# A change to a kernel

A Trainium2 kernel in Tile. Each change is traced through the code before it is run; then its result is given, and at the end why.

## The inputs

From the reference program:

~~~python
D_MODEL = 1024
BATCH = 1
SEQ = 1024
DEPTH = 1
GRID_W = 64
CTX_LEN = 256
D_MIX = D_MODEL
D_SSM = D_MIX // 2
SSM_HEADDIM = 64
SSM_HEADS = D_SSM // SSM_HEADDIM
SSM_STATE = 128
SSM_GROUPS = 2
SSM_CONV = 5
SSD_CHUNK = 128
XBC_DIM = D_SSM + 2 * SSM_GROUPS * SSM_STATE
D_CONV = D_MIX - D_SSM
CONV_WIDTH = 31
IN_COLS = D_SSM + XBC_DIM + 2 * SSM_HEADS + 2 * D_CONV
PEER_HEADS = 8
PEER_KEY_DIM = 256
N_KEYS = 128
N_EXPERTS = N_KEYS * N_KEYS
PEER_TOPK = 16
PEER_BLOCK = 128
EPS = 1e-6
kernel_name = "hymba_ssd_conformer_peer_dit_layer"
_first_inputs = setup_inputs
~~~

The reference program's inputs, by name, type and shape:

~~~text
x: float32 [1, 1024, 1024]
c: float32 [1, 1024]
ctx: float32 [1, 256, 1024]
c_ctx: float32 [1024]
ada_w: float32 [1, 1024, 6144]
ada_b: float32 [1, 6144]
norm1_w: float32 [1, 1024]
norm2_w: float32 [1, 1024]
w_in: float32 [1, 1024, 2576]
ssm_conv_w: float32 [1, 5, 1024]
ssm_conv_b: float32 [1, 1024]
ssm_dt_bias: float32 [1, 2, 8]
ssm_a_log: float32 [1, 2, 8]
ssm_d: float32 [1, 8]
ssm_norm_w: float32 [1, 512]
cfm_conv_w: float32 [1, 31, 512]
cfm_conv_b: float32 [1, 512]
cfm_ln_w: float32 [1, 512]
cfm_ln_b: float32 [1, 512]
w_out: float32 [1, 1024, 1024]
peer_wq: float32 [1, 1024, 2048]
peer_subkeys: float32 [1, 8, 2, 128, 128]
peer_u: float32 [1, 16384, 1024]
peer_v: float32 [1, 16384, 1024]
final_norm_w: float32 [1024]
~~~

## The kernel

This version passes the check below. Parts that the changes do not touch are left out, as marked.

~~~python
import math
from contextlib import ExitStack
import concourse.bass as bass
import concourse.tile as tile
from concourse import mybir
from concourse._compat import with_exitstack
F32 = mybir.dt.float32
F32R = mybir.dt.float32r
BF16 = mybir.dt.bfloat16
I32 = mybir.dt.int32
U32 = mybir.dt.uint32
AF = mybir.ActivationFunctionType
OP = mybir.AluOpType
PSUM = bass.MemoryType.PSUM
DRAM = bass.MemoryType.DRAM
P = 128
D = 1024
KD = D // P
T = 1024
NT = T // P
TC = 256
NTC = TC // P
TA = T + TC
NZ = NT + NTC
GW = 64
ROWS = T // GW
NH = 8
HD = 64
K5 = 5
K31 = 31
NEXP = 16384
# ... lines 32 to 37 stand in the diff
    nc.scalar.activation(hi, src, AF.Copy)
    (eng or nc.vector).scalar_tensor_tensor(lo, src, 1.0, hi.bitcast(F32), op0=OP.mult, op1=OP.subtract)
def mm3(nc, out, a, b, n, start=True, stop=True):
    for t, (i, j) in enumerate(((1, 0), (0, 1), (0, 0))):
        for k in range(n):
            nc.tensor.matmul(out, a(k)[i], b(k)[j], start=start and t == 0 and k == 0,
                             stop=stop and t == 2 and k == n - 1)
@with_exitstack
def layer_kernel(ctx, tc, A, dbg=None):
    nc = tc.nc
    dbg = dbg or (lambda name, ap: None)
    glob = ctx.enter_context(tc.tile_pool(name="glob", bufs=1))
    small = ctx.enter_context(tc.tile_pool(name="small", bufs=2))
    dram = ctx.enter_context(tc.tile_pool(name="dram", bufs=1, space=DRAM))
    cst = glob.tile([P, 5, P], F32, name="cst")
    nc.sync.dma_start(cst, A["consts"])
    ident, upper, lower, lt_s, gt_s = (cst[:, i] for i in range(5))
    ones = glob.tile([P, P], F32, name="ones")
    nc.vector.memset(ones, 1.0)
    epsc = glob.tile([P, 1], F32, name="epsc")
    nc.vector.memset(epsc, EPS)
    def rsqrt(dst, src, scale, shape, name):
        v = small.tile(shape, F32, name=name + "v")
        s = small.tile(shape, F32, name=name + "s")
        nc.vector.tensor_scalar(v, src, scale, EPS, op0=OP.mult, op1=OP.add)
        nc.scalar.activation(s, v, AF.Sqrt)
        nc.vector.reciprocal(s, s)
        q = small.tile(shape, F32, name=name + "q")
        nc.vector.tensor_tensor(q, s, s, op=OP.mult)
        nc.vector.tensor_tensor(q, q, v, op=OP.mult)
        nc.vector.tensor_scalar(q, q, -0.5, 1.5, op0=OP.mult, op1=OP.add)
        nc.vector.tensor_tensor(dst, q, s, op=OP.mult)
# ... lines 70 to 75 stand in the diff
    zs = mixp.tile([P, 4, T], F32, name="zs")
    xsT = mixp.tile([P, 4, TA + 4], F32, name="xsT")
    bc_st = ExitStack()
    bcT = bc_st.enter_context(tc.tile_pool(name="bcp", bufs=1)).tile([P, 4, TA + 4], F32, name="bcT")
    dt = mixp.tile([P, NZ, 16], F32, name="dt")
    inp = ExitStack()
    h1p = inp.enter_context(tc.tile_pool(name="h1p", bufs=1))
    psA = inp.enter_context(tc.tile_pool(name="psA", bufs=3, space=PSUM))
    h1h = h1p.tile([P, KD, TA], F32R, name="h1h")
    h1l = h1p.tile([P, KD, TA], F32R, name="h1l")
    with ExitStack() as st:
        lp = st.enter_context(tc.tile_pool(name="lp", bufs=3))
        lp1 = st.enter_context(tc.tile_pool(name="lp1", bufs=1))
        psB = st.enter_context(tc.tile_pool(name="psB", bufs=2, space=PSUM))
        cc = lp1.tile([P, KD, 2], F32, name="cc")
        nc.sync.dma_start(cc, A["cc"])
        sc = glob.tile([P, KD, 2], F32, name="sc")
        nc.scalar.activation(sc, cc, AF.Silu)
        adab = lp1.tile([P, 48], F32, name="adab")
        nc.sync.dma_start(adab, A["ada_b_c"])
        n1c = lp1.tile([P, KD], F32, name="n1c")
        nc.sync.dma_start(n1c, A["norm1_w_c"])
        n2c = glob.tile([P, KD], F32, name="n2c")
        nc.sync.dma_start(n2c, A["norm2_w_c"])
        ada = A["ada_w"].rearrange("(k p) n -> p k n", p=P)
        pm = psB.tile([P, 16, 2], F32, name="pm")
        for j4 in range(8):
            w = lp.tile([P, KD, 256], F32, name="ld")
            nc.sync.dma_start(w, ada[:, :, j4 * 256:(j4 + 1) * 256])
            for j in range(2):
                for k in range(KD):
                    nc.tensor.matmul(pm[:, j4 * 2 + j, :], w[:, k, j * P:(j + 1) * P], sc[:, k, :],
                                     start=k == 0, stop=k == KD - 1)
        modc = lp1.tile([P, 16, 2], F32, name="modc")
        nc.vector.tensor_tensor(modc, pm, adab[:, :16, None].to_broadcast([P, 16, 2]), op=OP.add)
        s1 = lp1.tile([P, KD, 2], F32, name="s1")
        nc.vector.tensor_scalar(s1, modc[:, 8:16], 1.0, None, op0=OP.add)
        nc.vector.tensor_tensor(s1, s1, n1c[:, :, None].to_broadcast([P, KD, 2]), op=OP.mult)
        ss = lp1.tile([P, NZ], F32, name="ss")
        for i in range(NZ):
            xt = lp.tile([P, D], F32, name="ld")
            src = A["x"] if i < NT else A["ctx"]
            o = (i if i < NT else i - NT) * P
            nc.sync.dma_start(xt, src[o:o + P, :])
            nc.scalar.activation(xt, xt, AF.Square, accum_out=ss[:, i:i + 1])
        r1 = lp1.tile([P, NZ], F32, name="r1")
        rsqrt(r1, ss, 1.0 / D, [P, NZ], "r1")
        prb = psA.tile([P, D], F32, name="pa")
        prc = psB.tile([P, TC], F32, name="pm")
        for i in range(NT):
            nc.tensor.matmul(prb[:, i * P:(i + 1) * P], r1[:, i:i + 1].to_broadcast([P, P]), ident, start=True, stop=True)
# ... lines 127 to 142 left out
    with ExitStack() as st:
        wp = st.enter_context(tc.tile_pool(name="wp", bufs=2))
        cp = st.enter_context(tc.tile_pool(name="cp", bufs=3))
# ... lines 146 to 157 left out
        def project(chunk, ctx_too, out, out_c):
            w = wp.tile([P, KD, P], F32, name="w")
            nc.sync.dma_start(w, A["w_in_t"][chunk])
            wh = wp.tile([P, KD, P], F32R, name="wh")
            wl = wp.tile([P, KD, P], F32R, name="wl")
            hi_lo(nc, wh, wl, w)
            for half in range(2):
                sl = slice(half * 512, half * 512 + 512)
                mm3(nc, out[:, sl], lambda k: (wh[:, k], wl[:, k]), lambda k: (h1h[:, k, sl], h1l[:, k, sl]), KD)
            if ctx_too:
                sl = slice(T, TA)
                mm3(nc, out_c, lambda k: (wh[:, k], wl[:, k]), lambda k: (h1h[:, k, sl], h1l[:, k, sl]), KD)
        for i in range(4):
            pv = psA.tile([P, T], F32, name="pa")
            project(12 + i, False, pv, None)
            pg = psA.tile([P, T], F32, name="pa")
# ... lines 174 to 179 left out
            acc = cfm[:, i].rearrange("p (r c) -> p r c", c=GW)
            half = K31 // 2
            nc.vector.tensor_scalar(cfm[:, i], uf, cw31[:, i, half:half + 1], cb31[:, i:i + 1], op0=OP.mult, op1=OP.add)
            n = GW if i < 2 else ROWS
            for o in range(-half, half + 1):
                if o == 0 or abs(o) >= n:
                    continue
                dst, src = slice(max(0, -o), n - max(0, o)), slice(max(0, o), n + min(0, o))
# ... lines 188 to 193 left out
            pz = psA.tile([P, T], F32, name="pa")
            project(i, False, pz, None)
            nc.scalar.activation(zs[:, i], pz, AF.Silu)
        pd = psA.tile([P, T], F32, name="pa")
# ... lines 198 to 211 left out
        nc.scalar.activation(e, e, AF.Exp, scale=-1.0)
# ... lines 213 to 218 left out
        nc.vector.tensor_tensor(dt, dt, w, op=OP.add)
        nc.vector.tensor_scalar(u, e, 1.0 / 3, -0.5, op0=OP.mult, op1=OP.add)
        nc.vector.tensor_tensor(u, u, e, op=OP.mult)
        nc.vector.scalar_tensor_tensor(u, u, 1.0, e, op0=OP.add, op1=OP.mult)
        nc.vector.tensor_tensor(u, u, dt, op=OP.subtract)
        nc.vector.scalar_tensor_tensor(u, e, 0.01, u, op0=OP.is_lt, op1=OP.mult)
        nc.vector.tensor_tensor(dt, dt, u, op=OP.add)
        nc.vector.scalar_tensor_tensor(dt, v, 0.0, dt, op0=OP.max, op1=OP.add)
        dbg("dt", dt)
        for i in (4, 5, 6, 7, 0, 1, 2, 3):
            px = psA.tile([P, T], F32, name="pa")
# ... lines 230 to 236 left out
            nc.scalar.activation(xp[:, 2:T + 2], px, AF.Copy)
            if i < 6:
                nc.scalar.activation(xp[:, T + 6:T + 6 + TC], pxc, AF.Copy)
            dst = (xsT[:, i] if i < 4 else bcT[:, i - 4])[:, :n]
            nc.vector.tensor_scalar(dst, xp[:, :n], cw5[:, i, 0:1], None, op0=OP.mult)
            for k in range(1, K5):
                nc.vector.scalar_tensor_tensor(dst, xp[:, k:k + n], cw5[:, i, k:k + 1], dst, op0=OP.mult, op1=OP.add)
            nc.scalar.activation(dst, dst, AF.Silu, bias=cb5[:, i:i + 1])
        dbg("cv", cfm)
        mean_w = c1.tile([P, P], F32, name="mean_w")
        nc.vector.memset(mean_w, 1.0 / 512)
        pmn = psA.tile([P, T], F32, name="pa")
        for half in range(2):
            sl = slice(half * 512, half * 512 + 512)
            for i in range(4):
                nc.tensor.matmul(pmn[:, sl], mean_w, cfm[:, i, sl], start=i == 0, stop=i == 3)
        for i in range(4):
            nc.vector.tensor_tensor(cfm[:, i], cfm[:, i], pmn, op=OP.subtract)
        pvr = psA.tile([P, T], F32, name="pa")
        sqs = []
        for i in range(4):
            sq = cp.tile([P, T], F32, name="t")
            nc.scalar.activation(sq, cfm[:, i], AF.Square)
            for half in range(2):
                sl = slice(half * 512, half * 512 + 512)
                nc.tensor.matmul(pvr[:, sl], mean_w, sq[:, sl], start=i == 0, stop=i == 3)
        rs = cp.tile([P, T], F32, name="t")
        nc.scalar.activation(rs, pvr, AF.Sqrt, bias=epsc)
        nc.vector.reciprocal(rs, rs)
        for i in range(4):
            nc.vector.tensor_tensor(cfm[:, i], cfm[:, i], rs, op=OP.mult)
            nc.scalar.activation(cfm[:, i], cfm[:, i], AF.Silu, bias=lnb[:, i:i + 1], scale=lnw[:, i:i + 1])
        dbg("cfm", cfm)
        dbg("xsT", xsT)
# ... lines 271 to 278 stand in the diff
        return slice(z * P, z * P + P) if z < NT else slice(T + 4 + (z - NT) * P, T + 4 + (z - NT) * P + P)
    with ExitStack() as st:
        s1p = st.enter_context(tc.tile_pool(name="s1p", bufs=1))
        s2p = st.enter_context(tc.tile_pool(name="s2p", bufs=2))
        psS = st.enter_context(tc.tile_pool(name="psS", bufs=2, space=PSUM))
        psG = st.enter_context(tc.tile_pool(name="psG", bufs=1, space=PSUM))
        an = s1p.tile([P, 16], F32, name="an")
        nc.sync.dma_start(an, A["a_log"].partition_broadcast(P))
        nc.scalar.activation(an, an, AF.Exp)
        nc.vector.tensor_scalar(an, an, -1.0, None, op0=OP.mult)
        dcol = s1p.tile([P, 4], F32, name="dcol")
        nc.sync.dma_start(dcol, A["ssm_d_c"])
# ... lines 291 to 294 left out
        nc.vector.tensor_tensor(dta, dt, an[:, None].to_broadcast([P, NZ, 16]), op=OP.mult)
        wgt = s1p.tile([P, 2, NZ, 8], F32, name="wgt")
        pw = psS.tile([P, 2, NZ, 8], F32, name="ps")
        nc.tensor.matmul(pw[:, 0], gt_s, dta[:, :, 0:8], start=True, stop=True)
        nc.tensor.matmul(pw[:, 1], lt_s, dta[:, :, 8:16], start=True, stop=True)
        nc.scalar.activation(wgt, pw, AF.Exp)
# ... lines 301 to 303 left out
        pt = psS.tile([P, NZ, 16], F32, name="ps")
        nc.tensor.matmul(pt, ones, dta, start=True, stop=True)
        nc.scalar.activation(tot, pt, AF.Exp)
        xn, bn = {}, {}
        for z in list(range(NT, NZ)) + list(range(NT)):
            ctxz = z >= NT
            xn[z] = (s2p if ctxz else s1p).tile([P, 512], F32, name="xnc" if ctxz else f"xn{z}")
            bn[z] = (s2p if ctxz else s1p).tile([P, 256], F32, name="bnc" if ctxz else f"bn{z}")
            px = psS.tile([P, 4, P], F32, name="ps")
            for i in range(4):
                nc.tensor.transpose(px[:, i], xsT[:, i, cols(z)], ident)
            nc.scalar.activation(xn[z], px.rearrange("p a b -> p (a b)"), AF.Copy)
            pb = psS.tile([P, 2, P], F32, name="ps")
            for g in range(2):
                nc.tensor.transpose(pb[:, g], BT[:, g, cols(z)], ident)
            nc.scalar.activation(bn[z], pb.rearrange("p a b -> p (a b)"), AF.Copy)
        def state(z, d, h):
            xw = s2p.tile([P, NH, HD], F32, name="xw")
            nc.gpsimd.tensor_tensor(xw, xn[z].rearrange("p (h c) -> p h c", c=HD),
                                    wgt[:, d, z, :, None].to_broadcast([P, NH, HD]), op=OP.mult)
            ps = psS.tile([P, 512], F32, name="ps")
            for g in range(2):
                nc.tensor.matmul(ps[:, g * 256:g * 256 + 256], bn[z][:, g * P:g * P + P],
                                 xw[:, 4 * g:4 * g + 4].rearrange("p h c -> p (h c)"), start=True, stop=True)
            new = s1p.tile([P, 512], F32, name=f"hb{z}") if d == 1 else s2p.tile([P, 512], F32, name="hf")
            if h is None:
                nc.vector.tensor_copy(new, ps)
# ... lines 331 to 340 left out
        for i in range(4):
            nc.scalar.activation(y[:, i], y[:, i], AF.Copy, scale=dcol[:, i:i + 1])
        for z in range(NT - 1, 0, -1):
            hb[z - 1] = state(z, 1, hb[z])
        for z in range(NT):
            sl = slice(z * P, z * P + P)
            pf = s2p.tile([P, NH, P], F32, name="pf")
            pb = s2p.tile([P, NH, P], F32, name="pb")
            for d, (buf, tri) in enumerate(((pf, upper), (pb, lower))):
                nc.gpsimd.tensor_tensor(buf, tri[:, None].to_broadcast([P, NH, P]),
                                        dt[:, z, d * 8:d * 8 + 8, None].to_broadcast([P, NH, P]), op=OP.mult)
            psg = psG.tile([P, NH, P], F32, name="psg")
            for h in range(NH):
                nc.tensor.matmul(psg[:, h], ltA[:, h], pf[:, h], start=True, stop=False)
                nc.tensor.matmul(psg[:, h], ltA[:, 8 + h], pb[:, h], start=False, stop=True)
            em = s2p.tile([P, NH, P], F32, name="em", bufs=1)
            nc.scalar.activation(em, psg, AF.Exp)
            nc.vector.tensor_tensor(pf, pf, pb, op=OP.add)
            nc.vector.tensor_tensor(em, em, pf, op=OP.mult)
            pcb = psG.tile([P, 2, P], F32, name="pcb")
            for g in range(2):
                nc.tensor.matmul(pcb[:, g], BT[:, g, sl], CT[:, g, sl], start=True, stop=True)
            for g in range(2):
                nc.vector.tensor_tensor(em[:, 4 * g:4 * g + 4], em[:, 4 * g:4 * g + 4],
                                        pcb[:, g:g + 1].to_broadcast([P, 4, P]), op=OP.mult)
            pdg = psG.tile([P, 4, P], F32, name="pdg")
            for h in range(NH):
                nc.tensor.matmul(pdg[(h % 2) * HD:(h % 2) * HD + HD, h // 2], xn[z][:, h * HD:h * HD + HD], em[:, h],
                                 start=True, stop=True)
            nc.vector.tensor_tensor(y[:, :, sl], y[:, :, sl], pdg, op=OP.add)
            dtx = s2p.tile([P, 16, HD], F32, name="dtx", bufs=1)
            nc.scalar.activation(dtx, dta[:, z, :, None].to_broadcast([P, 16, HD]), AF.Copy)
            for d, (hs, tri) in enumerate(((hf, upper), (hb[z], lower))):
                pde = psS.tile([P, 4, P], F32, name="ps")
# ... lines 375 to 378 left out
                nc.scalar.activation(de, pde, AF.Exp)
                pof = psS.tile([P, 4, P], F32, name="ps")
                for q in range(4):
                    nc.tensor.matmul(pof[:, q], hs[:, q * P:q * P + P], CT[:, q // 2, sl], start=True, stop=True)
                nc.vector.tensor_tensor(de, de, pof, op=OP.mult)
                nc.vector.tensor_tensor(y[:, :, sl], y[:, :, sl], de, op=OP.add)
            if z + 1 < NT:
                hf = state(z, 0, hf)
        lpr = st.enter_context(tc.tile_pool(name="lpr", bufs=2))
        for j in range(32):
            w = lpr.tile([P, KD, P], F32, name="ld")
            cs = slice(2048 + j * P, 2048 + (j + 1) * P)
            nc.sync.dma_start(w, ada[:, :, cs])
            ab = lpr.tile([P, P], F32, name="adab_r")
            nc.sync.dma_start(ab, A["ada_b"][cs].partition_broadcast(P))
# ... lines 394 to 408 stand in the diff
            sk = lpr.tile([P, P], F32, name="sk")
            nc.sync.dma_start(sk, A["skT"][g])
            for k4 in range(2):
                pm = psS.tile([P, 4, P], F32, name="ps")
                for a in range(4):
                    k = k4 * 4 + a
                    nc.tensor.matmul(pm[:, a], wq[:, k * P:(k + 1) * P], sk, start=True, stop=True)
                ms = lpr.tile([P, 4, P], F32, name="ms")
                nc.scalar.activation(ms, pm, AF.Copy)
# ... lines 418 to 425 stand in the diff
        psO = st.enter_context(tc.tile_pool(name="psO", bufs=2, space=PSUM))
        psN = st.enter_context(tc.tile_pool(name="psN", bufs=2, space=PSUM))
        woh = op1.tile([P, KD, D], F32R, name="woh")
        wol = op1.tile([P, KD, D], F32R, name="wol")
        for k in range(KD):
            w = op2.tile([P, D], F32, name="wo")
            nc.sync.dma_start(w, A["w_out"][k * P:(k + 1) * P, :])
            hi_lo(nc, woh[:, k], wol[:, k], w)
        nw = op1.tile([P, 4], F32, name="nw")
        nc.sync.dma_start(nw, A["ssm_norm_w_c"])
        for z in range(NT):
            sl = slice(z * P, z * P + P)
            xr = op2.tile([P, D], F32, name="xr")
            nc.sync.dma_start(xr, A["x"][sl, :])
            cath = op2.tile([P, KD, P], F32R, name="cath")
            catl = op2.tile([P, KD, P], F32R, name="catl")
            hi_lo(nc, cath[:, 4:], catl[:, 4:], cfm[:, :, sl])
            g = y[:, :, sl]
            nc.vector.tensor_tensor(g, g, zs[:, :, sl], op=OP.mult)
            sq = op2.tile([P, 4, P], F32, name="sq")
            nc.scalar.activation(sq, g, AF.Square)
            pss = psN.tile([P, 2], F32, name="pss")
            for i in range(4):
                nc.tensor.matmul(pss[:, i // 2:i // 2 + 1], sq[:, i], ones[:, 0:1], start=i % 2 == 0, stop=i % 2 == 1)
            rg = op2.tile([P, 2], F32, name="rg")
# ... lines 451 to 456 stand in the diff
                for q, (k0, k1) in enumerate(((4, 8), (0, 2), (2, 4))):
                    p = psO.tile([P, 512], F32, name=f"po{q}")
# ... lines 459 to 618 stand in the diff
    c = np.ascontiguousarray
    def col(a, n):
        return c(a.reshape(n, P).T)
    w_in = i["w_in"][0]
    order = np.concatenate([np.arange(0, 1536), np.arange(1552, 2576)])
    wt = np.zeros((21, P, KD, P), np.float32)
    wt[:20] = w_in[:, order].reshape(KD, P, 20, P).transpose(2, 1, 0, 3)
    wt[20, :, :, :16] = w_in[:, 1536:1552].reshape(KD, P, 16).transpose(1, 0, 2)
    tri = np.arange(P)
    consts = np.stack([np.eye(P), tri[:, None] <= tri[None], tri[:, None] >= tri[None], tri[:, None] < tri[None],
# ... lines 629 to 635 stand in the diff
        "norm1_w_c": col(i["norm1_w"][0], KD), "norm2_w_c": col(i["norm2_w"][0], KD), "norm2_w": i["norm2_w"][0],
        "w_in_t": wt,
        "ssm_conv_w_c": c(i["ssm_conv_w"][0].reshape(K5, 8, P).transpose(2, 1, 0)),
        "ssm_conv_b_c": col(i["ssm_conv_b"][0], 8),
        "dt_bias": c(i["ssm_dt_bias"][0].reshape(16)), "a_log": c(i["ssm_a_log"][0].reshape(16)),
        "ssm_d_c": c(np.repeat(i["ssm_d"][0], HD).reshape(4, P).T),
        "ssm_norm_w_c": col(i["ssm_norm_w"][0], 4),
        "cfm_conv_w_c": c(i["cfm_conv_w"][0].reshape(K31, 4, P).transpose(2, 1, 0)),
        "cfm_vec_c": c(np.stack([i["cfm_conv_b"][0], i["cfm_ln_w"][0], i["cfm_ln_b"][0]]).reshape(3, 4, P).transpose(2, 0, 1)),
# ... lines 645 to 651 stand in the diff
    import numpy as _np
    import concourse.bacc as _bacc
    from concourse.bass_utils import run_bass_kernel_spmd as _run
    nc = _bacc.Bacc("TRN2", target_bir_lowering=False, num_devices=1)
    arrays, aps = {}, {}
    for name, a in layout(inputs).items():
        a = _np.ascontiguousarray(a)
        arrays[f"in_{name}_dram"] = a
        aps[name] = nc.dram_tensor(f"in_{name}_dram", a.shape, mybir.dt.from_np(a.dtype), kind="ExternalInput").ap()
    aps["out"] = nc.dram_tensor("out_0_dram", (T, D), F32, kind="ExternalOutput").ap()
    with tile.TileContext(nc) as tc:
        layer_kernel(tc, aps)
    r = _run(nc, [arrays], core_ids=[0])
    return r.results[0]["out_0_dram"].reshape(1, T, D)
~~~

## The check

Each version is built for the chip and then run in the instruction-level simulator with its race detector on. The run must end, and the outputs must be finite and agree with the reference within bounds. A version can fail by a data race, a semaphore race, a deadlock, NaN or inf, wrong values, a read of memory that it has not written, or a refusal by the build. The simulator fills memory that was never written with NaN and refuses most reads of bytes that still belong to an earlier tile. Tile gives a tile its slot at its first write; tiles of one tag take their slots in the order in which the code first writes them, while other ready work may be reordered; a deadlock over slots is found when the kernel is built.

## Change 1, to the kernel above

~~~diff
--- before.py
+++ after.py
@@ -32,6 +32,10 @@
 TOPK = 16
 EPS = 1e-6
 NEG = -3.0e38
+ND = 5
+TD = ND * P
+TH = TD // 2
+GE = 8
 STAIR = [(i, TOPK // (i + 1)) for i in range(TOPK)]
 NCAND = sum(n for _, n in STAIR)
 def hi_lo(nc, hi, lo, src, eng=None):
@@ -70,6 +74,10 @@
     s2c = glob.tile([P, KD], F32, name="s2c")
     b2c = glob.tile([P, KD], F32, name="b2c")
     m_dram = dram.tile([D, 2048], F32, name="m_dram")
+    row_dram = dram.tile([3, D], F32, name="row_dram")
+    x1_dram = dram.tile([T, D], F32, name="x1_dram")
+    h2_dram = dram.tile([P, KD, TD], F32, name="h2_dram")
+    g_dram = dram.tile([ND, P, P, P], F32, name="g_dram")
     mix = ExitStack()
     mixp = mix.enter_context(tc.tile_pool(name="mixp", bufs=1))
     cfm = mixp.tile([P, 4, T], F32, name="cfm")
@@ -271,8 +279,7 @@
         dbg("bcT", bcT[:, 0:2])
         dbg("cT", bcT[:, 2:4, :T])
     inp.close()
-    rows = ctx.enter_context(tc.tile_pool(name="rows", bufs=1, side="right"))
-    modr = rows.tile([P, 4, D], F32, name="modr")
+    gater = mixp.tile([P, D], F32, name="gater")
     y = xsT[:, :, :T]
     BT, CT = bcT[:, 0:2], bcT[:, 2:4]
     def cols(z):
@@ -394,15 +401,17 @@
             pr = psS.tile([P, P], F32, name="ps")
             for k in range(KD):
                 nc.tensor.matmul(pr, sc[:, k, 0:1].to_broadcast([P, P]), w[:, k, :], start=k == 0, stop=k == KD - 1)
-            nc.vector.tensor_tensor(modr[:, j // 8, (j % 8) * P:(j % 8) * P + P], pr, ab, op=OP.add)
-        s2t = lpr.tile([P, P], F32, name="s2t")
-        for k in range(KD):
-            for row, dst in ((1, b2c), (2, s2c)):
-                nc.vector.scalar_tensor_tensor(s2t, modr[:, row, k * P:(k + 1) * P], 1.0, ident, op0=OP.mult,
-                                               op1=OP.mult, accum_out=dst[:, k:k + 1])
+            row, k = j // KD, j % KD
+            mr = gater[:, k * P:(k + 1) * P] if row == 0 else lpr.tile([P, P], F32, name="mr")
+            nc.vector.tensor_tensor(mr, pr, ab, op=OP.add)
+            if row:
+                nc.sync.dma_start(row_dram[row - 1:row, k * P:(k + 1) * P], mr[0:1])
+            if row in (1, 2):
+                s2t = lpr.tile([P, P], F32, name="s2t")
+                nc.vector.scalar_tensor_tensor(s2t, mr, 1.0, ident, op0=OP.mult, op1=OP.mult,
+                                               accum_out=(b2c if row == 1 else s2c)[:, k:k + 1])
         nc.vector.tensor_scalar(s2c, s2c, 1.0, None, op0=OP.add)
         nc.vector.tensor_tensor(s2c, s2c, n2c, op=OP.mult)
-        dbg("modr", modr)
         for g in range(16):
             wq = lpr.tile([P, D], F32, name="ld")
             nc.sync.dma_start(wq, A["wqT"][g * P:(g + 1) * P, :])
@@ -418,8 +427,13 @@
                 nc.sync.dma_start(m_dram.rearrange("(k p) n -> p k n", p=P)[:, k4 * 4:k4 * 4 + 4, g * P:(g + 1) * P], ms)
         dbg("y", y)
     bc_st.close()
-    late = ctx.enter_context(tc.tile_pool(name="late", bufs=1, side="right"))
-    x1 = late.tile([P, NT, D], F32, name="x1")
+    tops = ctx.enter_context(tc.tile_pool(name="tops", bufs=1, side="right"))
+    r2 = tops.tile([P, NT], F32, name="r2")
+    gates = tops.tile([P, NT - ND, P], F32, name="gates")
+    idx = tops.tile([P, NT - ND, P], I32, name="idx")
+    sel = ExitStack()
+    h2p = sel.enter_context(tc.tile_pool(name="h2p", bufs=1, side="right"))
+    h2T = h2p.tile([P, KD, T], F32, name="h2T")
     with ExitStack() as st:
         op1 = st.enter_context(tc.tile_pool(name="op1", bufs=1))
         op2 = st.enter_context(tc.tile_pool(name="op2", bufs=2))
@@ -451,6 +465,7 @@
             rsqrt(rg, pss, 1.0 / 256, [P, 2], "rg")
             nc.gpsimd.tensor_tensor(g, g, nw[:, :, None].to_broadcast([P, 4, P]), op=OP.mult)
             hi_lo(nc, cath[:, :4], catl[:, :4], g)
+            x1 = op2.tile([P, D], F32, name="x1")
             for half in range(2):
                 cs = slice(half * 512, half * 512 + 512)
                 ps = []
@@ -459,160 +474,262 @@
                     mm3(nc, p, lambda k: (cath[:, k0 + k], catl[:, k0 + k]),
                         lambda k: (woh[:, k0 + k, cs], wol[:, k0 + k, cs]), k1 - k0)
                     ps.append(p)
-                o = x1[:, z, cs]
+                o = x1[:, cs]
                 nc.scalar.activation(o, ps[1], AF.Copy, scale=rg[:, 0:1])
                 nc.vector.scalar_tensor_tensor(o, ps[2], rg[:, 1:2], o, op0=OP.mult, op1=OP.add)
                 nc.vector.tensor_tensor(o, o, ps[0], op=OP.add)
-                nc.vector.tensor_tensor(o, o, modr[:, 0, cs], op=OP.mult)
+                nc.vector.tensor_tensor(o, o, gater[:, cs], op=OP.mult)
                 nc.vector.tensor_tensor(o, o, xr[:, cs], op=OP.add)
-        dbg("x1", x1)
+            nc.sync.dma_start(x1_dram[sl], x1)
+            ss = op2.tile([P, 1], F32, name="ss")
+            nc.scalar.activation(xr, x1, AF.Square, accum_out=ss)
+            rsqrt(r2[:, z:z + 1], ss, 1.0 / D, [P, 1], "r2")
+            nc.scalar.activation(xr, x1, AF.Copy, scale=r2[:, z:z + 1])
+            for k4 in range(2):
+                pt = psO.tile([P, 4, P], F32, name="po0")
+                for a in range(4):
+                    k = k4 * 4 + a
+                    nc.tensor.transpose(pt[:, a], xr[:, k * P:(k + 1) * P], ident)
+                for a in range(4):
+                    k = k4 * 4 + a
+                    nc.scalar.activation(h2T[:, k, sl], pt[:, a], AF.Identity, bias=b2c[:, k:k + 1], scale=s2c[:, k:k + 1])
+            if z < ND:
+                nc.sync.dma_start(h2_dram[:, :, sl], h2T[:, :, sl])
     mix.close()
-    late2 = ctx.enter_context(tc.tile_pool(name="late2", bufs=1, side="right"))
-    ss2 = late2.tile([P, NT], F32, name="ss2")
-    r2 = late2.tile([P, NT], F32, name="r2")
-    gates = late2.tile([P, NT, P], F32, name="gates")
-    idx = late2.tile([P, NT, P], I32, name="idx")
+    dbg("h2T", h2T)
     with ExitStack() as st:
         tp1 = st.enter_context(tc.tile_pool(name="tp1", bufs=1))
         tp2 = st.enter_context(tc.tile_pool(name="tp2", bufs=2))
-        hp = st.enter_context(tc.tile_pool(name="hp", bufs=1))
+        gst = st.enter_context(tc.tile_pool(name="gst", bufs=2))
+        psQ = st.enter_context(tc.tile_pool(name="psQ", bufs=2, space=PSUM))
         psT = st.enter_context(tc.tile_pool(name="psT", bufs=2, space=PSUM))
-        psQ = st.enter_context(tc.tile_pool(name="psQ", bufs=2, space=PSUM))
-        iot = tp1.tile([P, NCAND], F32, name="iot")
-        nc.sync.dma_start(iot, A["iota50"].partition_broadcast(P))
-        h2h = hp.tile([P, KD, T], F32R, name="h2h")
-        h2l = hp.tile([P, KD, T], F32R, name="h2l")
-        nst = ExitStack()
-        np2 = nst.enter_context(tc.tile_pool(name="np2", bufs=2))
-        for z in range(NT):
-            sq = np2.tile([P, D], F32, name="sqn")
-            nc.scalar.activation(sq, x1[:, z], AF.Square, accum_out=ss2[:, z:z + 1])
-            rsqrt(r2[:, z:z + 1], ss2[:, z:z + 1], 1.0 / D, [P, 1], "r2")
-            xn = np2.tile([P, D], F32, name="xn2")
-            nc.scalar.activation(xn, x1[:, z], AF.Copy, scale=r2[:, z:z + 1])
-            for kk in range(2):
-                pt = psT.tile([P, 4, P], F32, name="pt")
-                for a in range(4):
-                    k = kk * 4 + a
-                    nc.tensor.transpose(pt[:, a], xn[:, k * P:(k + 1) * P], ident)
-                f = np2.tile([P, 4, P], F32, name="h2f")
-                for a in range(4):
-                    k = kk * 4 + a
-                    nc.scalar.activation(f[:, a], pt[:, a], AF.Identity, bias=b2c[:, k:k + 1], scale=s2c[:, k:k + 1])
-                sl = slice(z * P, (z + 1) * P)
-                hi_lo(nc, h2h[:, kk * 4:kk * 4 + 4, sl], h2l[:, kk * 4:kk * 4 + 4, sl], f)
-        nst.close()
-        mp = st.enter_context(tc.tile_pool(name="mp", bufs=10))
-        dbg("h2h", h2h.bitcast(F32))
+        psG = st.enter_context(tc.tile_pool(name="psG2", bufs=3, space=PSUM))
+        iot = tp1.tile([P, P], F32, name="iot")
+        nc.sync.dma_start(iot, A["iota"].partition_broadcast(P))
+        m = tp1.tile([P, KD, 2048], F32, name="m")
         for hh in range(4):
-            mh, ml = [], []
             for k in range(KD):
-                mh.append(mp.tile([P, 512], F32R, name="mh"))
-                ml.append(mp.tile([P, 512], F32R, name="ml"))
-                m = tp2.tile([P, 512], F32, name="m")
-                nc.sync.dma_start(m, m_dram[k * P:(k + 1) * P, hh * 512:(hh + 1) * 512])
-                hi_lo(nc, mh[k], ml[k], m)
-            for z in range(NT):
-                sl = slice(z * P, (z + 1) * P)
+                cs = slice(hh * 512, hh * 512 + 512)
+                nc.sync.dma_start(m[:, k, cs], m_dram[k * P:(k + 1) * P, cs])
+        def select(z):
+            sl = slice(z * P, (z + 1) * P)
+            v = tp2.tile([P, NH, 2, TOPK], F32, name="v")
+            ix = tp2.tile([P, NH, 2, TOPK], U32, name="ix")
+            for hh in range(4):
                 ps = psQ.tile([P, 512], F32, name="pq")
-                mm3(nc, ps, lambda k: (h2h[:, k, sl], h2l[:, k, sl]), lambda k: (mh[k], ml[k]), KD)
+                for k in range(KD):
+                    nc.tensor.matmul(ps, h2T[:, k, sl], m[:, k, hh * 512:hh * 512 + 512], start=k == 0, stop=k == KD - 1)
                 s = tp2.tile([P, 4, P], F32, name="s")
                 nc.scalar.activation(s.rearrange("p a b -> p (a b)"), ps, AF.Copy)
-                v = tp2.tile([P, 2, 2, TOPK], F32, name="v")
-                ix = tp2.tile([P, 2, 2, TOPK], U32, name="ix")
                 for q in range(4):
-                    vq, iq = v[:, q // 2, q % 2], ix[:, q // 2, q % 2]
+                    vq, iq = v[:, 2 * hh + q // 2, q % 2], ix[:, 2 * hh + q // 2, q % 2]
                     scr = tp2.tile([P, P], F32, name="scr")
                     nc.vector.max(vq[:, 0:8], s[:, q])
                     nc.vector.max_index(iq[:, 0:8], vq[:, 0:8], s[:, q])
                     nc.vector.match_replace(scr, vq[:, 0:8], s[:, q], NEG)
                     nc.vector.max(vq[:, 8:16], scr)
                     nc.vector.max_index(iq[:, 8:16], vq[:, 8:16], scr)
-                ixf = tp2.tile([P, 2, 2, TOPK], F32, name="ixf")
-                nc.vector.tensor_copy(ixf, ix)
-                nc.vector.tensor_scalar(ixf[:, :, 0], ixf[:, :, 0], float(P), None, op0=OP.mult)
-                cand = tp2.tile([P, 2, 2, NCAND], F32, name="cand")
-                o = 0
-                groups = [(i, i + 1, n) for i, n in STAIR if n > 2] + [(5, 8, 2), (8, 16, 1)]
-                for i0, i1, n in groups:
-                    for src, c in ((v, cand[:, 0]), (ixf, cand[:, 1])):
-                        m_ = i1 - i0
-                        nc.vector.tensor_tensor(c[:, :, o:o + m_ * n].rearrange("p h (a b) -> p h a b", b=n),
-                                                src[:, :, 0, i0:i1, None].to_broadcast([P, 2, m_, n]),
-                                                src[:, :, 1, None, 0:n].to_broadcast([P, 2, m_, n]), op=OP.add)
-                    o += (i1 - i0) * n
-                best = tp2.tile([P, 2, TOPK], F32, name="best")
-                pos = tp2.tile([P, 2, TOPK], U32, name="pos")
-                for q in range(2):
-                    c2 = tp2.tile([P, NCAND], F32, name="c2")
-                    nc.vector.max(best[:, q, 0:8], cand[:, 0, q])
-                    nc.vector.max_index(pos[:, q, 0:8], best[:, q, 0:8], cand[:, 0, q])
-                    nc.vector.match_replace(c2, best[:, q, 0:8], cand[:, 0, q], NEG)
-                    nc.vector.max(best[:, q, 8:16], c2)
-                    nc.vector.max_index(pos[:, q, 8:16], best[:, q, 8:16], c2)
-                posf = tp2.tile([P, 2, TOPK], F32, name="posf")
-                nc.vector.tensor_copy(posf, pos)
-                oh = tp2.tile([P, 2, TOPK, NCAND], F32, name="oh")
-                ef = tp2.tile([P, 2, TOPK], F32, name="ef")
-                for q in range(2):
-                    nc.vector.tensor_tensor(oh[:, q], posf[:, q, :, None].to_broadcast([P, TOPK, NCAND]),
-                                            iot[:, None].to_broadcast([P, TOPK, NCAND]), op=OP.is_equal)
-                    nc.gpsimd.tensor_tensor(oh[:, q], oh[:, q], cand[:, 1, q, None].to_broadcast([P, TOPK, NCAND]), op=OP.mult)
-                nc.vector.tensor_reduce(ef, oh, axis=mybir.AxisListType.X, op=OP.add)
-                hs = slice(hh * 32, hh * 32 + 32)
-                nc.vector.tensor_copy(idx[:, z, hs].rearrange("p (h k) -> p h k", k=TOPK), ef)
-                eb = tp2.tile([P, 2, TOPK], F32, name="eb")
-                nc.vector.tensor_tensor(eb, best, best[:, :, 0:1].to_broadcast([P, 2, TOPK]), op=OP.subtract)
-                nc.scalar.activation(eb, eb, AF.Exp)
-                sm = tp2.tile([P, 2], F32, name="sm")
-                nc.vector.tensor_reduce(sm, eb, axis=mybir.AxisListType.X, op=OP.add)
-                nc.vector.reciprocal(sm, sm)
-                nc.vector.tensor_tensor(gates[:, z, hs].rearrange("p (h k) -> p h k", k=TOPK), eb,
-                                        sm[:, :, None].to_broadcast([P, 2, TOPK]), op=OP.mult)
+            ixf = tp2.tile([P, NH, 2, TOPK], F32, name="ixf", bufs=1)
+            nc.vector.tensor_copy(ixf, ix)
+            nc.vector.tensor_scalar(ixf[:, :, 0], ixf[:, :, 0], float(P), None, op0=OP.mult)
+            cand = tp2.tile([P, 2, NH, NCAND], F32, name="cand", bufs=1)
+            o = 0
+            for i0, i1, n in [(i, i + 1, n) for i, n in STAIR if n > 2] + [(5, 8, 2), (8, 16, 1)]:
+                w = i1 - i0
+                for src, c in ((v, cand[:, 0]), (ixf, cand[:, 1])):
+                    nc.vector.tensor_tensor(c[:, :, o:o + w * n].rearrange("p h (a b) -> p h a b", b=n),
+                                            src[:, :, 0, i0:i1, None].to_broadcast([P, NH, w, n]),
+                                            src[:, :, 1, None, 0:n].to_broadcast([P, NH, w, n]), op=OP.add)
+                o += w * n
+            best = tp2.tile([P, NH, TOPK], F32, name="best", bufs=1)
+            pos = tp2.tile([P, NH, TOPK], U32, name="pos", bufs=1)
+            posf = tp2.tile([P, NH, TOPK], F32, name="posf", bufs=1)
+            ef = tp2.tile([P, NH, TOPK], F32, name="ef")
+            for q in range(NH):
+                c2 = tp2.tile([P, NCAND], F32, name="c2")
+                nc.vector.max(best[:, q, 0:8], cand[:, 0, q])
+                nc.vector.max_index(pos[:, q, 0:8], best[:, q, 0:8], cand[:, 0, q])
+                nc.vector.match_replace(c2, best[:, q, 0:8], cand[:, 0, q], NEG)
+                nc.vector.max(best[:, q, 8:16], c2)
+                nc.vector.max_index(pos[:, q, 8:16], best[:, q, 8:16], c2)
+            nc.vector.tensor_copy(posf, pos)
+            for q in range(NH):
+                oh = tp2.tile([P, TOPK, NCAND], F32, name="oh")
+                nc.vector.tensor_tensor(oh, posf[:, q, :, None].to_broadcast([P, TOPK, NCAND]),
+                                        iot[:, None, :NCAND].to_broadcast([P, TOPK, NCAND]), op=OP.is_equal)
+                nc.gpsimd.tensor_tensor(oh, oh, cand[:, 1, q, None].to_broadcast([P, TOPK, NCAND]), op=OP.mult)
+                nc.vector.tensor_reduce(ef[:, q], oh, axis=mybir.AxisListType.X, op=OP.add)
+            eb = tp2.tile([P, NH, TOPK], F32, name="eb", bufs=1)
+            nc.vector.tensor_tensor(eb, best, best[:, :, 0:1].to_broadcast([P, NH, TOPK]), op=OP.subtract)
+            nc.scalar.activation(eb, eb, AF.Exp)
+            sm = tp2.tile([P, NH], F32, name="sm")
+            nc.vector.tensor_reduce(sm, eb, axis=mybir.AxisListType.X, op=OP.add)
+            nc.vector.reciprocal(sm, sm)
+            gt = gates[:, z - ND] if z >= ND else tp2.tile([P, P], F32, name="gt")
+            nc.vector.tensor_tensor(gt.rearrange("p (h k) -> p h k", k=TOPK), eb,
+                                    sm[:, :, None].to_broadcast([P, NH, TOPK]), op=OP.mult)
+            return ef.rearrange("p h k -> p (h k)"), gt
+        for z in range(ND, NT):
+            ef, _ = select(z)
+            nc.vector.tensor_copy(idx[:, z - ND], ef)
+        dbg("idx", idx)
         dbg("gates", gates)
-        dbg("idx", idx)
+        for z in range(ND):
+            ef, gt = select(z)
+            ei = tp2.tile([P, 2, P], I32, name="ei", bufs=1)
+            nc.vector.tensor_copy(ei[:, 0], ef)
+            nc.vector.tensor_scalar(ei[:, 1], ei[:, 0], P - 1, None, op0=OP.bitwise_and)
+            nc.vector.tensor_scalar(ei[:, 0], ei[:, 0], 7, None, op0=OP.logical_shift_right)
+            e2 = tp2.tile([P, 2, P], F32, name="e2", bufs=1)
+            nc.vector.tensor_copy(e2, ei)
+            pt = psT.tile([P, 3, P], F32, name="pt")
+            for j, src in enumerate((e2[:, 0], e2[:, 1], gt)):
+                nc.tensor.transpose(pt[:, j], src, ident)
+            tr = tp2.tile([P, 3, P], F32, name="tr")
+            nc.scalar.activation(tr, pt, AF.Copy)
+            stg = [gst.tile([P, P // 2, P], F32, name="stg") for _ in range(2)]
+            for t4 in range(P // 4):
+                pg = psG.tile([P, 4, P], F32, name="pg")
+                oo = tp2.tile([P, 4, 2, P], F32, name="oo")
+                for j in range(4):
+                    t = t4 * 4 + j
+                    nc.gpsimd.scalar_tensor_tensor(oo[:, j, 0], iot, tr[:, 0, t:t + 1], ones, op0=OP.is_equal, op1=OP.mult)
+                    nc.vector.tensor_scalar(oo[:, j, 1], iot, tr[:, 1, t:t + 1], tr[:, 2, t:t + 1], op0=OP.is_equal, op1=OP.mult)
+                    nc.tensor.matmul(pg[:, j], oo[:, j, 1], oo[:, j, 0], start=True, stop=True)
+                for half in range(2):
+                    nc.scalar.activation(stg[half][:, :, t4 * 4:t4 * 4 + 4].rearrange("p i t -> p t i"),
+                                         pg[:, :, half * 64:half * 64 + 64], AF.Copy)
+            for half in range(2):
+                nc.sync.dma_start(g_dram[z, :, half * 64:half * 64 + 64, :], stg[half])
+    sel.close()
     with ExitStack() as st:
-        gp1 = st.enter_context(tc.tile_pool(name="gp1", bufs=1))
-        gp2 = st.enter_context(tc.tile_pool(name="gp2", bufs=2))
-        gp = st.enter_context(tc.tile_pool(name="gp", bufs=8))
-        junk = gp1.tile([P, D], F32, name="junk")
-        fw = gp1.tile([P, D], F32, name="fw")
-        nc.sync.dma_start(fw, A["final_norm_w"].partition_broadcast(P))
-        n2r = gp1.tile([P, D], F32, name="n2r")
-        nc.sync.dma_start(n2r, A["norm2_w"].partition_broadcast(P))
-        s2r = modr[:, 2]
-        nc.vector.scalar_tensor_tensor(s2r, s2r, 1.0, n2r, op0=OP.add, op1=OP.mult)
-        for z in range(NT):
-            h2 = gp2.tile([P, D], F32, name="h2n")
-            nc.vector.scalar_tensor_tensor(h2, x1[:, z], r2[:, z:z + 1], s2r, op0=OP.mult, op1=OP.mult)
-            nc.vector.tensor_tensor(h2, h2, modr[:, 1], op=OP.add)
-            act = gp2.tile([P, P], F32, name="act")
-            for e in range(P):
-                g = gp.tile([P, D], F32, name="gr")
-                nc.gpsimd.indirect_dma_start(out=g, out_offset=None, in_=A["peer_u"],
-                                             in_offset=bass.IndirectOffsetOnAxis(ap=idx[:, z, e:e + 1], axis=0))
-                nc.vector.scalar_tensor_tensor(junk, g, 1.0, h2, op0=OP.mult, op1=OP.mult, accum_out=act[:, e:e + 1])
-            wv = gp2.tile([P, P], F32, name="wv")
-            nc.scalar.activation(wv, act, AF.Gelu)
-            nc.vector.tensor_tensor(wv, wv, gates[:, z], op=OP.mult)
-            acc = gp2.tile([P, D], F32, name="acc")
-            for e in range(P):
-                g = gp.tile([P, D], F32, name="gr")
-                nc.gpsimd.indirect_dma_start(out=g, out_offset=None, in_=A["peer_v"],
-                                             in_offset=bass.IndirectOffsetOnAxis(ap=idx[:, z, e:e + 1], axis=0))
-                if e == 0:
-                    nc.vector.tensor_scalar(acc, g, wv[:, 0:1], None, op0=OP.mult)
+        ep1 = st.enter_context(tc.tile_pool(name="ep1", bufs=1))
+        ep2 = st.enter_context(tc.tile_pool(name="ep2", bufs=2))
+        wpl = st.enter_context(tc.tile_pool(name="wpl", bufs=GE + 3))
+        gp = st.enter_context(tc.tile_pool(name="gp", bufs=5))
+        psA = st.enter_context(tc.tile_pool(name="psE", bufs=3, space=PSUM))
+        psV = st.enter_context(tc.tile_pool(name="psV", bufs=1, space=PSUM))
+        hh2 = ep1.tile([P, KD, TD], F32R, name="hh2")
+        hl2 = ep1.tile([P, KD, TD], F32R, name="hl2")
+        for k in range(KD):
+            hf2 = ep2.tile([P, TD], F32, name="ga")
+            nc.sync.dma_start(hf2, h2_dram[:, k])
+            hi_lo(nc, hh2[:, k], hl2[:, k], hf2)
+        acc = ep1.tile([P, ND, D], F32, name="acc")
+        def finish(z, a):
+            xt = gp.tile([P, D], F32, name="gr")
+            nc.sync.dma_start(xt, x1_dram[z * P:(z + 1) * P, :])
+            rw = gp.tile([P, D], F32, name="gr")
+            nc.sync.dma_start(rw, row_dram[2].partition_broadcast(P))
+            nc.vector.tensor_tensor(a, a, rw, op=OP.mult)
+            nc.vector.tensor_tensor(a, a, xt, op=OP.add)
+            sf = ep2.tile([P, 2], F32, name="sf")
+            nc.scalar.activation(xt, a, AF.Square, accum_out=sf[:, 0:1])
+            rsqrt(sf[:, 1:2], sf[:, 0:1], 1.0 / D, [P, 1], "rf")
+            fw = gp.tile([P, D], F32, name="gr")
+            nc.sync.dma_start(fw, A["final_norm_w"].partition_broadcast(P))
+            nc.vector.scalar_tensor_tensor(a, a, sf[:, 1:2], fw, op0=OP.mult, op1=OP.mult)
+            nc.sync.dma_start(A["out"][z * P:(z + 1) * P, :], a)
+        def gathered():
+            for b in range(NT - ND):
+                h2 = ep1.tile([P, D], F32, name="h2n")
+                nc.sync.dma_start(h2, x1_dram[(ND + b) * P:(ND + b + 1) * P, :])
+                rw = [gp.tile([P, D], F32, name="gr") for _ in range(3)]
+                for t, src in zip(rw, (row_dram[1], A["norm2_w"], row_dram[0])):
+                    nc.sync.dma_start(t, src.partition_broadcast(P))
+                nc.vector.scalar_tensor_tensor(rw[0], rw[0], 1.0, rw[1], op0=OP.add, op1=OP.mult)
+                nc.vector.scalar_tensor_tensor(h2, h2, r2[:, ND + b:ND + b + 1], rw[0], op0=OP.mult, op1=OP.mult)
+                nc.vector.tensor_tensor(h2, h2, rw[2], op=OP.add)
+                act = ep2.tile([P, P], F32, name="act")
+                for e in range(P):
+                    g = gp.tile([P, D], F32, name="gr")
+                    nc.gpsimd.indirect_dma_start(out=g, out_offset=None, in_=A["peer_u"],
+                                                 in_offset=bass.IndirectOffsetOnAxis(ap=idx[:, b, e:e + 1], axis=0))
+                    nc.vector.scalar_tensor_tensor(g, g, 1.0, h2, op0=OP.mult, op1=OP.mult, accum_out=act[:, e:e + 1])
+                    yield
+                wv = ep2.tile([P, P], F32, name="wv")
+                nc.scalar.activation(wv, act, AF.Gelu)
+                nc.vector.tensor_tensor(wv, wv, gates[:, b], op=OP.mult)
+                ac = ep2.tile([P, D], F32, name="ac", bufs=1)
+                for e in range(P):
+                    g = gp.tile([P, D], F32, name="gr")
+                    nc.gpsimd.indirect_dma_start(out=g, out_offset=None, in_=A["peer_v"],
+                                                 in_offset=bass.IndirectOffsetOnAxis(ap=idx[:, b, e:e + 1], axis=0))
+                    if e == 0:
+                        nc.vector.tensor_scalar(ac, g, wv[:, 0:1], None, op0=OP.mult)
+                    else:
+                        nc.vector.scalar_tensor_tensor(ac, g, wv[:, e:e + 1], ac, op0=OP.mult, op1=OP.add)
+                    yield
+                dbg(f"peer{ND + b}", ac)
+                finish(ND + b, ac)
+        steps = gathered()
+        n_steps = (NT - ND) * 2 * P
+        units = [0, 0]
+        def advance(n):
+            units[0] += n
+            while units[1] < units[0] * n_steps // (NEXP // P * 4):
+                next(steps, None)
+                units[1] += 1
+        W = {}
+        def expert_in(e):
+            u = ep2.tile([P, KD, P], F32, name="u")
+            nc.sync.dma_start(u, A["peer_ut"][e])
+            uh = ep2.tile([P, KD, P], F32R, name="uh")
+            ul = ep2.tile([P, KD, P], F32R, name="ul")
+            hi_lo(nc, uh, ul, u, nc.gpsimd)
+            gm = ep2.tile([P, ND, P], F32, name="gm")
+            nc.sync.dma_start(gm, g_dram[:, :, e, :].rearrange("b p t -> p b t"))
+            ga = ep2.tile([P, TD], F32, name="ga")
+            for half in range(2):
+                sl = slice(half * TH, half * TH + TH)
+                pa = psA.tile([P, TH], F32, name="pa")
+                mm3(nc, pa, lambda k: (uh[:, k], ul[:, k]), lambda k: (hh2[:, k, sl], hl2[:, k, sl]), KD)
+                nc.scalar.activation(ga[:, sl], pa, AF.Gelu)
+            nc.vector.tensor_tensor(ga, ga, gm.rearrange("p b t -> p (b t)"), op=OP.mult)
+            wh = wpl.tile([P, TD], F32R, name="wh")
+            wl = wpl.tile([P, TD], F32R, name="wl")
+            hi_lo(nc, wh, wl, ga)
+            W[e] = (wh, wl)
+            advance(2)
+        def expert_out(g, half):
+            cs = slice(half * 512, half * 512 + 512)
+            pv = [psV.tile([P, 512], F32, name=f"pv{t}") for t in range(ND)]
+            for i in range(GE):
+                e = g * GE + i
+                wh, wl = W[e]
+                v = ep2.tile([P, 512], F32, name="v")
+                nc.sync.dma_start(v, A["peer_v"][e * P:(e + 1) * P, cs])
+                vh = ep2.tile([P, 512], F32R, name="vh")
+                vl = ep2.tile([P, 512], F32R, name="vl")
+                hi_lo(nc, vh, vl, v, nc.gpsimd)
+                for t in range(ND):
+                    sl = slice(t * P, t * P + P)
+                    nc.tensor.matmul(pv[t], wl[:, sl], vh, start=i == 0, stop=False)
+                    nc.tensor.matmul(pv[t], wh[:, sl], vl, start=False, stop=False)
+                    nc.tensor.matmul(pv[t], wh[:, sl], vh, start=False, stop=i == GE - 1)
+                advance(1)
+            for t in range(ND):
+                if g == 0:
+                    nc.scalar.activation(acc[:, t, cs], pv[t], AF.Copy)
                 else:
-                    nc.vector.scalar_tensor_tensor(acc, g, wv[:, e:e + 1], acc, op0=OP.mult, op1=OP.add)
-            dbg(f"peer{z}", acc)
-            nc.vector.tensor_tensor(acc, acc, modr[:, 3], op=OP.mult)
-            nc.vector.tensor_tensor(acc, acc, x1[:, z], op=OP.add)
-            sf = gp2.tile([P, 2], F32, name="sf")
-            nc.scalar.activation(junk, acc, AF.Square, accum_out=sf[:, 0:1])
-            rsqrt(sf[:, 1:2], sf[:, 0:1], 1.0 / D, [P, 1], "rf")
-            ot = gp2.tile([P, D], F32, name="ot")
-            nc.vector.scalar_tensor_tensor(ot, acc, sf[:, 1:2], fw, op0=OP.mult, op1=OP.mult)
-            nc.sync.dma_start(A["out"][z * P:(z + 1) * P, :], ot)
+                    nc.vector.tensor_tensor(acc[:, t, cs], acc[:, t, cs], pv[t], op=OP.add)
+        NG = NEXP // P // GE
+        for i in range(GE):
+            expert_in(i)
+        for g in range(NG):
+            expert_out(g, 0)
+            if g + 1 < NG:
+                for i in range(2):
+                    expert_in((g + 1) * GE + i)
+            expert_out(g, 1)
+            if g + 1 < NG:
+                for i in range(2, GE):
+                    expert_in((g + 1) * GE + i)
+        for _ in steps:
+            pass
+        for z in range(ND):
+            dbg(f"peer{z}", acc[:, z])
+            finish(z, acc[:, z])
 def layout(inputs):
     import numpy as np
     i = {k: np.asarray(v) for k, v in inputs.items()}
@@ -629,7 +746,7 @@
                        tri[:, None] > tri[None]], 1).astype(np.float32)
     return {
         "consts": consts,
-        "iota50": np.arange(NCAND).astype(np.float32),
+        "iota": np.arange(P).astype(np.float32),
         "x": c(i["x"][0]), "xT": c(i["x"][0].T), "ctx": c(i["ctx"][0]), "ctxT": c(i["ctx"][0].T),
         "cc": c(np.stack([i["c"][0], i["c_ctx"]], 1).reshape(KD, P, 2).transpose(1, 0, 2)),
         "ada_w": i["ada_w"][0], "ada_b": i["ada_b"][0], "ada_b_c": col(i["ada_b"][0], 48),
@@ -645,7 +762,8 @@
         "w_out": i["w_out"][0],
         "wqT": c(i["peer_wq"][0].T),
         "skT": c(i["peer_subkeys"][0].reshape(16, P, P).transpose(0, 2, 1)),
-        "peer_u": i["peer_u"][0], "peer_v": i["peer_v"][0],
+        "peer_u": i["peer_u"][0], "peer_ut": c(i["peer_u"][0].reshape(P, P, KD, P).transpose(0, 3, 2, 1)),
+        "peer_v": i["peer_v"][0],
         "final_norm_w": i["final_norm_w"],
     }
 def kernel(**inputs):
~~~

### Trace

1. Hunks in order.
   - Constants: `ND=5`, `TD=640`, `TH=320`, `GE=8`.
   - DRAM tiles: `row_dram`, `x1_dram`, `h2_dram`, `g_dram`.
   - `modr` (16 KiB) becomes `gater` (4 KiB, pool `mixp`) plus `mr` pieces sent to `row_dram`.
   - `x1` becomes a per-block `op2` tile. Norm and transpose move into the out-projection loop, through tag `po0`, and fill `h2T`.
   - Right-side pools are now `tops` and `h2p`.
   - Selection becomes `select(z)` with fp32 matmuls and a resident `m`. A one-hot build for z < 5 writes `g_dram`.
   - The final stage is dense over experts for 5 blocks, with gathers for 3 blocks, using pools `ep1`, `ep2`, `wpl`, `gp`, `psE`, `psV`.
   - `layout`: `iota` has 128 entries, and `peer_ut` is added.

2. Rows. j = 0..7 gives row 0, so `mr` is `gater[:, k*P:(k+1)*P]`, and all 1024 columns are written. j = 8 gives row 1, k = 0, and writes `row_dram[0:1, 0:128]`. j = 31 gives row 3, k = 7, and writes `row_dram[2:3, 896:1024]`. Shift, scale and gate therefore sit in rows 0, 1 and 2. `gathered` reads `(row_dram[1], A["norm2_w"], row_dram[0])` as scale, weight and shift, and `finish` reads `row_dram[2]` as the gate. Each `b2c`/`s2c` column gets one `accum_out`, for rows 1 and 2. The names match their writers.

3. Does `gater` make an earlier phase overflow? `mixp` grows by 4096 B, and part of the conv phase's tiles is left out, so that total cannot be formed. The SSM phase shrinks: 16384 B leave, while 4096 B and two 512 B `mr` slots arrive.

4. Out-projection space, per partition.
   - glob: 2560+512+32+64+32+32+32 = 3264. small: 960. `mixp`: 16384+16384+20544+640+4096 = 58048.
   - `tops`: 3104. `h2T`: 32768. `op1`: 65568.
   - `op2`: wo, xr, cath, catl at 8192 each, sq 4096, x1 8192, rg 64, ss 64 = 45184.
   - Sum 208896, against about 208 KiB. It fits with about 3,900 B left on the printed tiles.
   - PSUM: three `po` tags × 2 plus `pss` × 2 = 8 banks. `pt` is [P,4,P] = 2048 B and reuses tag `po0`.

5. Could tag `po0` lock up? First writes per z are po0 (half 0), po0 (half 1), pt, pt. The third needs the half 0 tile freed by `o, ps[0]` on Vector, which depends only on earlier code. `xr` is read by the last residual add before `activation(xr, x1, AF.Square...)` overwrites it, and that add is a dependency of x1. No cycle appears.

6. `h2T[:, k, sl]` is written for k = 0..7 and z = 0..7, all 1024 columns. For z = 4, `sl` = 512..639, inside `h2_dram`'s 640. `r2[:, z:z+1]` is written for every z and lives in `tops`. The later reads of `h2_dram[:, k]`, `x1_dram` and `r2` are all covered.

7. Selection space: glob and small 4224; `tops` 3104; `h2T` 32768; `tp1` 512+65536 = 66048.
   - `tp2`: v 2048, ix 2048, s 4096, scr 1024, ixf 1024, cand 3200, best/pos/posf 1536, ef 1024, c2 448, oh 6400, eb 512, sm 64, gt 1024, ei 1024, e2 1024, tr 3072, oo 8192 = 37760.
   - `gst`: 2 × 32768 = 65536.
   - Sum 209440, leaving about 3,400 B. PSUM is 2+2+3 = 7 banks.

8. `select`: hh = 3, q = 3 gives head 7, part 1, the last entry of `v`. Candidate offsets are 16+8+5+4+3 = 36, then 3·2 = 42, then 8·1 = 50 = `NCAND`, so `cand` is filled. `iot[:, None, :NCAND]` reads 50 of 128 entries. `ef[:, q]` is written for all 8 heads. The fp32 matmul replaces the three-term split and loses no accuracy by design. Every operand of the Pool multiply is in SBUF.

9. Integer split: `ei[:, 0]` holds id < 16384. `ei[:, 1]` takes the AND with 127 before `ei[:, 0]` is shifted in place by 7. The Trainium skill (DVE scalar operands page) says bitwise ops work on raw bits and an immediate is a raw 32-bit pattern. The Python integers 127 and 7 are the right patterns if the builder encodes them as integers, which the printed lines do not show. The tile is I32, so nothing on the page points the other way.

10. One-hot build. `tr[slot, 0|1|2, token]` holds high key, low key and gate. For t = 0, the matmul of `oo[:, j, 1]` by `oo[:, j, 0]` gives out[low, high] = sum of gates. Four closed groups use disjoint 128-column ranges of one bank. The copy's output view and input are both [P,4,64]. t4 = 31 writes tokens 124..127, so each `stg` is complete before its DMA. Two `stg` tiles of one tag have two slots; the next z waits for the earlier DMAs. Repeated experts across heads add their gates, which matches the gathered sum.

11. Is the expert axis consistent? The write is `g_dram[z, low, high, t]`; the read `g_dram[:, :, e, :]` takes high = e and puts low on partitions. `peer_ut` after `transpose(0, 3, 2, 1)` is [high, d, k, low], so `pa` has low on partitions. `peer_v[e*P:(e+1)*P]` has low on its rows. All three agree, and d matches `h2T`'s partition within block k.

12. Final-stage PSUM: `pa` 1280 B × 3 plus five `pv` tags = 8 banks. Each `pv[t]` bank has one group: start at i = 0 on the wl·vh product, stop at i = 7. `pa` matmuls interleaved between them use other banks. SBUF: ep1 65536, ep2 53312, wpl 56320, gp 20480, tops 3104, glob and small 4224 = 202976, well inside.

13. Could `wpl` deadlock? There are 11 slots per tag. Eight tiles are live, then `expert_out(0, 0)`, then experts 8 and 9 make ten. `expert_out(0, 1)` holds the last reads of 0..7 and precedes experts 10..15. Expert 10 takes slot 11, and expert 11 waits for expert 0, whose last read is earlier code. At g = 15 no new input is made. It closes.

14. Generator: units are 128·2 + 2·128 = 512 and steps are 3·256 = 768, so `advance` ends at 768 yields. The last `finish` runs in `for _ in steps`. `gp` holds at most three needed `gr` tiles (`rw` or finish's xt/rw/fw) of five. `h2n` and `ac` have one slot each, and their next writes depend only on earlier reads. `acc` is first written at g = 0 by copy for both halves, then added to.

15. `finish`: every `a` is written before it is read, and blocks 0..4 and 5..7 cover all of `out`. DMAs that read `x1_dram`, `row_dram` and `g_dram` need the writer's completion semaphore, as the Trainium skill's DMA page says. These are pool tiles of `dram`, tracked by access like `m_dram`. `hi_lo(..., nc.gpsimd)` uses SBUF operands only; the ISA form of `scalar_tensor_tensor` on Pool is something the Trainium skill does not restrict.

16. Weighing: no certain fault was found. The remaining doubts are the unseen conv-phase total with 4 KiB more, the integer immediates, and the Pool `scalar_tensor_tensor`. The riskiest new access is the strided `g_dram[:, :, e, :]` read, closed by both halves of `g_dram[z, :, half * 64:half * 64 + 64, :]` being written for all five z. The forecast is a pass.

Verdict before the run: it passes the check (chance of passing: 82 in 100).

### Result

The version was refused by the build.

~~~text
ValueError: I-5965: Engine Pool is invalid for TensorScalarPtr instruction. Must be DVE. A scalar_tensor_tensor runs only on the Vector engine (DVE), and the compiler refuses the program. Use nc.vector.scalar_tensor_tensor
  line 781, in kernel: layer_kernel(tc, aps)
  line 596, in layer_kernel: nc.gpsimd.scalar_tensor_tensor(oo[:, j, 0], iot, tr[:, 0, t:t + 1], ones, op0=OP.is_equal, op1=OP.mult)
~~~

## Trying a fix

The message names a TensorScalarPtr instruction on Pool, at the one-hot build's `nc.gpsimd.scalar_tensor_tensor(oo[:, j, 0], iot, ...)`, and says that the operation runs only on the Vector engine. Change 1 added that line. It also added the same slip at `hi_lo(nc, uh, ul, u, nc.gpsimd)` and `hi_lo(nc, vh, vl, v, nc.gpsimd)`: `hi_lo` calls `(eng or nc.vector).scalar_tensor_tensor`, so its fifth argument selects Pool. The build stopped at the first of the three. A repair can issue all three on Vector. Naming `nc.vector` in the one-hot line and dropping the fifth argument at both calls does this with operands and arithmetic unchanged. A Pool `tensor_tensor` with `is_equal` might keep the load there, but no printed line uses that operation on Pool.

~~~diff
--- before.py
+++ after.py
@@ -594,5 +594,5 @@
                 for j in range(4):
                     t = t4 * 4 + j
-                    nc.gpsimd.scalar_tensor_tensor(oo[:, j, 0], iot, tr[:, 0, t:t + 1], ones, op0=OP.is_equal, op1=OP.mult)
+                    nc.vector.scalar_tensor_tensor(oo[:, j, 0], iot, tr[:, 0, t:t + 1], ones, op0=OP.is_equal, op1=OP.mult)
                     nc.vector.tensor_scalar(oo[:, j, 1], iot, tr[:, 1, t:t + 1], tr[:, 2, t:t + 1], op0=OP.is_equal, op1=OP.mult)
                     nc.tensor.matmul(pg[:, j], oo[:, j, 1], oo[:, j, 0], start=True, stop=True)
@@ -677,5 +677,5 @@
             uh = ep2.tile([P, KD, P], F32R, name="uh")
             ul = ep2.tile([P, KD, P], F32R, name="ul")
-            hi_lo(nc, uh, ul, u, nc.gpsimd)
+            hi_lo(nc, uh, ul, u)
             gm = ep2.tile([P, ND, P], F32, name="gm")
             nc.sync.dma_start(gm, g_dram[:, :, e, :].rearrange("b p t -> p b t"))
@@ -702,5 +702,5 @@
                 vh = ep2.tile([P, 512], F32R, name="vh")
                 vl = ep2.tile([P, 512], F32R, name="vl")
-                hi_lo(nc, vh, vl, v, nc.gpsimd)
+                hi_lo(nc, vh, vl, v)
                 for t in range(ND):
                     sl = slice(t * P, t * P + P)
~~~

After the patch no printed `scalar_tensor_tensor` is issued on Pool, and Vector already runs this operation on the same kinds of operands. No tile, slot or byte is added, so the space totals stay as they were. The remaining risk is a second fault that the refusal hid: the integer immediates 127 and 7, the conv phase with 4096 B more in `mixp`, or a slot order in the last stage. Those look sound as far as printed, so a pass is likely. Chance of passing: 82 in 100.

The patched version passed the check.

The refusal named only the first of the three Pool issues; the pass shows that with all three on Vector the check finds no other fault. The patched version was not run on a chip. The patch cures the fault for the check and keeps the arithmetic. It gives up the Pool share of the one-hot build and of both splits, and leaves `eng` in `hi_lo` unused by any printed call. The body of `hi_lo` was another place to mend the two splits. No run tested the hunks singly.

## Why change 1 failed

The deciding rule is that `scalar_tensor_tensor` runs on the Vector engine alone, wherever its operands lie. It comes from the build's message. Before the change, the printed direct calls named `nc.vector`, and those through `hi_lo` were protected by its default `eng or nc.vector`: no printed call there passed an engine.

On a chip. The build refuses this version, so no program exists and nothing reaches a chip.

The trace in hindsight. Step 15 went wrong. It met the right question, "the ISA form of `scalar_tensor_tensor` on Pool", and closed it with "something the Trainium skill does not restrict". That does not show that the build accepts the instruction on Pool. Step 16 kept it as a doubt but still forecast a pass.

Step 10 walked the one-hot build without quoting its `nc.gpsimd.scalar_tensor_tensor` line.

The code gave a warning. Every printed `scalar_tensor_tensor` of the passing kernel runs on `nc.vector` or on the default of `hi_lo`, while its printed Pool compute calls are `tensor_tensor`. The change brought the first printed use of this pair of engine and instruction. That made it unproven; the refusal itself is the build's rule.

The byte sums 208896, 209440 and 202976, the 512 units and the 768 steps recount correctly. Step 8's remark that the fp32 matmul "loses no accuracy by design" was asserted without a test; the patched version's pass shows only that the outputs stay within the bounds. That pass also settles, for the check, the other two doubts of step 16: the conv-phase total and the integer immediates.

To carry over. When a change moves an instruction to `nc.gpsimd`, directly or through a helper's engine argument, check that this exact instruction is allowed on Pool. SBUF operands are not enough, and `scalar_tensor_tensor` is accepted only on the Vector engine.
